# A change to a kernel

A Trainium2 kernel in Tile. Each change is traced through the code before it is run; then its result is given, and at the end why.

## The inputs

From the reference program:

~~~python
D_MODEL = 1024
BATCH = 1
SEQ = 1024
DEPTH = 2
DEC_BATCH = 8
DEC_SEQ = 8
PAST_LEN = 8192
PAGE_SIZE = 128
N_MIXERS = 2
N_CONV_LAYERS = (DEPTH + 1) // 2
N_RWKV_LAYERS = DEPTH // 2
CONV_WIDTH = 31
CONV_STATE = CONV_WIDTH - 1
RWKV_HEAD = 64
RWKV_HEADS = D_MODEL // RWKV_HEAD
DECAY_LORA = 64
AAA_LORA = 64
MV_LORA = 32
GATE_LORA = 160
LNX_EPS = 64e-5
MEM_LEN = 256
XA_HEADS = 4
XA_HEAD_DIM = D_MODEL // XA_HEADS
D_FF = 4 * D_MODEL
RMS_EPS = 1e-6
LN_EPS = 1e-5
L2_EPS = 1e-12
kernel_name = 'hybrid_conformer_rwkv7_memxattn_step'
_first_inputs = setup_inputs
_narrow_inputs = setup_inputs
~~~

The reference program's inputs, by name, type and shape:

~~~text
x_prompt: float32 [1, 1024, 1024]
x_sample: float32 [8, 8, 1024]
mem_prompt: float32 [1, 256, 1024]
cache_mem_k: float32 [2, 8, 256, 4, 256]
cache_mem_v: float32 [2, 8, 256, 4, 256]
state_conv: float32 [1, 8, 30, 1024]
state_shift: float32 [1, 8, 1024]
state_wkv: float32 [1, 8, 16, 64, 64]
norm_g: float32 [2, 3, 1024]
final_g: float32 [1024]
cv_w_in: float32 [1, 1024, 2048]
cv_b_in: float32 [1, 2048]
cv_w_dw: float32 [1, 31, 1024]
cv_b_dw: float32 [1, 1024]
cv_ln_g: float32 [1, 1024]
cv_ln_b: float32 [1, 1024]
cv_w_out: float32 [1, 1024, 1024]
cv_b_out: float32 [1, 1024]
rw_mix: float32 [1, 6, 1024]
rw_w_r: float32 [1, 1024, 1024]
rw_w_k: float32 [1, 1024, 1024]
rw_w_v: float32 [1, 1024, 1024]
rw_w_o: float32 [1, 1024, 1024]
rw_w0: float32 [1, 1024]
rw_w1: float32 [1, 1024, 64]
rw_w2: float32 [1, 64, 1024]
rw_a0: float32 [1, 1024]
rw_a1: float32 [1, 1024, 64]
rw_a2: float32 [1, 64, 1024]
rw_v0: float32 [0, 1024]
rw_v1: float32 [0, 1024, 32]
rw_v2: float32 [0, 32, 1024]
rw_g1: float32 [1, 1024, 160]
rw_g2: float32 [1, 160, 1024]
rw_k_k: float32 [1, 1024]
rw_k_a: float32 [1, 1024]
rw_r_k: float32 [1, 16, 64]
rw_lnx_g: float32 [1, 1024]
rw_lnx_b: float32 [1, 1024]
xa_w_q: float32 [2, 1024, 1024]
xa_w_kv: float32 [2, 1024, 2048]
xa_w_o: float32 [2, 1024, 1024]
mlp_w_up: float32 [2, 1024, 4096]
mlp_w_down: float32 [2, 4096, 1024]
~~~

## The kernel

This version passes the check below. Parts that the changes do not touch are left out, as marked.

~~~python
import math
from contextlib import ExitStack
import concourse.bass as bass
import concourse.tile as tile
from concourse import mybir
F32 = mybir.dt.float32
I32 = mybir.dt.int32
F32R = mybir.dt.float32r
AF = mybir.ActivationFunctionType
ALU = mybir.AluOpType
AX = mybir.AxisListType
PSUM = bass.MemoryType.PSUM
DRAM = bass.MemoryType.DRAM
ADD, SUB, MUL, MAX = ALU.add, ALU.subtract, ALU.mult, ALU.max
P = 128
D = 1024
NC8 = D // P
SEQ = 1024
NSEQ = 8
DSEQ = 8
NT = SEQ + NSEQ * DSEQ
PARTS = [(0, 512, [(0, 256), (256, 256)]), (512, 576, [(0, 288), (288, 288)])]
# ... lines 23 to 28 left out
L2_MIN = 1e-24
DECAY = math.exp(-0.5)
GUESS, STEPS = float(0x5F376908), (1.5008789, 1.5000006)
VEC = {}
# ... lines 33 to 36 left out
    VEC[_n] = (_off, _w)
    _off += _w
NVEC = _off
CON = {}
# ... lines 41 to 44 left out
    CON[_n] = (_off, _w)
# ... lines 46 to 52 left out
class Stream:
# ... lines 54 to 60 left out
    def pool(self, ctx, name, bufs=1, **k):
        return ctx.enter_context(self.tc.tile_pool(name=self.name + name, bufs=bufs, reuse_waits="tile", side=self.side, **k))
# ... lines 63 to 66 left out
        self.bufs = TMP.get(self.name + name, TMP[self.name])
        self.ps = self.pool(ctx, "ps" + name, space=PSUM)
    def bank(self, tag="d"):
        if tag not in self.banks:
            tag = "d"
        return self.ps.tile([P, 512], F32, tag=tag, name=self.name + "_" + tag, bufs=self.banks[tag])
# ... lines 73 to 77 left out
    def put(self):
        if self.due:
            dst, wt = self.due
            self.nc.sync.dma_start(out=dst, in_=wt[:, 1].bitcast(F32))
            self.due = None
    def load(self, src, cols=1024, rows=P, lo=None, slot=None, share=None):
        self.put()
        if slot is None:
            slot = self.ring[self.turn % len(self.ring)]
            self.turn += 1
        if lo == "whole":
            pool, tag, n = slot
            wt = pool.tile([P, 2, 1024], F32, tag=tag, name="wf", bufs=n)
            self.nc.sync.dma_start(out=wt[:rows, 0, :cols], in_=src)
            return wt
        pool, tag, n = self.raw
        raw = pool.tile([P, 1024], F32, tag=tag, name="raw", bufs=n)
        self.nc.sync.dma_start(out=raw[:rows, :cols], in_=src)
        pool, tag, n = slot
        wt = pool.tile([P, 2, 1024], F32R, tag=tag, name="wt", bufs=n)
        if share is not None and self.part:
            self.nc.scalar.copy(wt[:, 0], raw)
            self.nc.sync.dma_start(out=wt[:, 1].bitcast(F32), in_=share)
            return wt
        self.loads += 1
        if self.every and self.loads % self.every == 0:
            lo = self.nc.gpsimd
        self.split(wt[:rows, 0, :cols], wt[:rows, 1, :cols], raw[:rows, :cols], lo)
        if share is not None:
            self.due = share, wt
        return wt
    def weights(self, srcs):
        return Weights(self, srcs)
    def prod(self, out, terms):
        last = len(terms) - 1
        for i, (wh, wl, mh, ml) in enumerate(terms):
            self.nc.tensor.matmul(out, lhsT=wh, rhs=mh, start=(i == 0), stop=False)
            self.nc.tensor.matmul(out, lhsT=wh, rhs=ml, start=False, stop=False)
            self.nc.tensor.matmul(out, lhsT=wl, rhs=mh, start=False, stop=(i == last))
class Weights:
    def __init__(self, stream, srcs):
        self.stream, self.srcs, self.tiles = stream, list(srcs), []
        self.more(1)
    def more(self, used):
        while self.srcs and len(self.tiles) + used < self.stream.deep:
            self.tiles.append(self.stream.load(*self.srcs.pop(0)))
    def take(self, k):
        while len(self.tiles) < k:
            self.tiles.append(self.stream.load(*self.srcs.pop(0)))
        t, self.tiles = self.tiles[:k], self.tiles[k:]
# ... lines 128 to 131 left out
def body(tc, nc, es, a, o):
    def pool(ctx, name, bufs=1, **k):
        return ctx.enter_context(tc.tile_pool(name=name, bufs=bufs, reuse_waits="tile", **k))
    const = pool(es, "const")
    dram = es.enter_context(tc.tile_pool(name="dram", bufs=1, space=DRAM))
    vec = const.tile([P, NVEC], F32, name="vec")
    nc.sync.dma_start(out=vec, in_=a["vec"])
    def col(name, c):
        off = VEC[name][0] + c
        return vec[:, off:off + 1]
    def con_tile(pool, name):
        off, w = CON[name]
        t = pool.tile([P, w], F32, name="c_" + name, tag="c_" + name)
        nc.sync.dma_start(out=t, in_=a["con"][:, off:off + w])
        return t
    ident = con_tile(const, "ident")
    means = con_tile(const, "means")
    epsv = const.tile([P, 1], F32, name="epsv")
    nc.vector.memset(epsv, LNX_EPS)
    last = const.tile([P, NC8], F32, name="last")
    hist = const.tile([P, NC8, HIST], F32, name="hist")
# ... lines 153 to 158 stand in the diff
    RAW = (rawp, "raw", RAWS)
    xt = [None, None]
    def use_part(ctx, s, name):
        n = PARTS[s.part][1]
        s.use_ring([(s.pool(ctx, "ring" + name), "w", RING.get(s.name + name, 2))])
        hp = s.pool(ctx, "part" + name)
        s.x1 = hp.tile([P, NC8, 1 + n], F32, name="x" + s.name + name)
        s.x = xt[s.part] = s.x1[:, :, 1:]
        s.hp = hp
    def pair(s):
        return [s.hp.tile([P, NC8, PARTS[s.part][1]], F32R, tag=t, name=t + s.name) for t in ("hA", "hB")]
    def load_x(part, src, tiles=None):
        for t0, n in tiles or PARTS[part][2]:
            nc.sync.dma_start(out=xt[part][:, :, t0:t0 + n], in_=src[:, :, t0:t0 + n])
    def rsqrt(pool, v):
        y, t = (pool.tile([P, v.shape[1]], F32, tag=n, name=n, bufs=2) for n in ("ny", "nt"))
        nc.vector.tensor_scalar(out=y.bitcast(I32), in0=v.bitcast(I32), scalar1=-0.5, scalar2=GUESS, op0=MUL, op1=ADD)
        for c in STEPS:
            nc.vector.scalar_tensor_tensor(out=t, in0=y, scalar=-0.5, in1=v, op0=MUL, op1=MUL)
            nc.vector.tensor_mul(t, t, y)
            nc.vector.scalar_tensor_tensor(out=v if c == STEPS[-1] else y, in0=t, scalar=c, in1=y, op0=ADD, op1=MUL)
    def groups(n):
        return [(g, slice(g * P, min(n, g * P + P)), min(n - g * P, P)) for g in range(-(-n // P))]
    def rstd(s, sums, n, eps):
        ps = s.bank("nm")
        v = s.tmp.tile([P, 3], F32, tag="nv", name="nv", bufs=2)
        if n % P:
            nc.gpsimd.memset(v[:, n // P:], 1.0)
        for g, ts, m in groups(n):
            srcs = sums(ts)
            for i, src in enumerate(srcs):
# ... lines 190 to 192 left out
        for g, ts, m in groups(n):
            nc.tensor.matmul(ps[:, P + g * P:P + g * P + m], lhsT=v[:m, g:g + 1].broadcast_to([m, P]), rhs=ident[:m, :m],
# ... lines 195 to 200 left out
    def norm_steps(s, x, gname, g0, emit, tiles):
        for t0, n in tiles:
            acc = s.small("acc")
            for c in range(NC8):
                sq = acc if c == 0 else s.small("sq")
                nc.scalar.activation(sq[:, :n], x[:, c, t0:t0 + n], AF.Square)
                if c:
                    nc.vector.tensor_add(acc[:, :n], acc[:, :n], sq[:, :n])
            yield 3
            rs = rstd(s, lambda ts: [acc[:, ts]], n, RMS_EPS)
            yield 2
            for c in range(NC8):
                emit(c, t0, n, x[:, c, t0:t0 + n], col(gname, g0 + c), rs[:, :n])
# ... lines 214 to 220 left out
    def wide(wt, h, tt, K=8):
        t0, n = tt
        return [(wt[:, 0, k * P:k * P + P], wt[:, 1, k * P:k * P + P], h[0][:, k, t0:t0 + n], h[1][:, k, t0:t0 + n])
                for k in range(K)]
    def gemm(s, weights, h, tiles, evac, last=0):
        for m0, k in [(m, 1) for m in range(NC8 - last)] + [(NC8 - last, last)] * (last > 0):
            wts = weights.take(k)
            for t0, n in tiles:
                for m, wt in enumerate(wts, m0):
                    ps = s.bank()
# ... lines 231 to 238 left out
    def memory(s, h, l):
# ... lines 240 to 248 left out
        for e in range(8):
# ... lines 250 to 252 left out
            sb = s.small("ev")
# ... lines 254 to 257 left out
        for eh in range(2):
            ps = [s.bank() for _ in range(2)]
            for kp in range(4):
                wt, = weights.take(1)
                for mt in range(2):
                    for k in (2 * kp, 2 * kp + 1):
                        lh, ll = (t[:, k, mt * P:mt * P + P] for t in (mh, ml))
# ... lines 265 to 269 left out
            for mt in range(2):
                for h2 in range(2):
                    sb = s.small("ev")
                    nc.scalar.copy(sb[:, :256], ps[mt][:, h2 * 256:h2 * 256 + 256])
                    e0 = eh * 512 + h2 * 256
                    nc.sync.dma_start(out=o["mem_v"][l, mt, :, e0:e0 + 256], in_=sb[:, :256])
                    nc.sync.dma_start(out=kvs[l, 2 * eh + h2, :, 512 + mt * 256:768 + mt * 256], in_=sb[:, :256])
    def convolve(s, cq, part):
        p0, np_, tiles = PARTS[part]
# ... lines 279 to 388 left out
    def conv_out(s, part, h):
        _, np_, tiles = PARTS[part]
        weights = s.weights([(a["cv_w_out"][m], 1024, P) for m in range(8)])
        z = xt[part]
        for t0, n in tiles:
# ... lines 394 to 400 left out
            for c in range(NC8):
                zc = z[:, c, t0:t0 + n]
                nc.vector.tensor_sub(zc, zc, mean[:, :n])
                sq = acc if c == 0 else s.small("sq")
# ... lines 405 to 423 left out
    def attention(s, ap, l, part, h, deep, kv_slot, nmask=1):
        _, np_, tiles = PARTS[part]
# ... lines 426 to 431 left out
        for t0, n in tiles:
# ... lines 433 to 479 left out
        if samples is not None:
            sq = ap.tile([P, NC8, 2, 64], F32R, tag="sq2", name="sq2")
# ... lines 482 to 540 left out
        def s_out(b):
# ... lines 542 to 544 left out
            for hp in range(2):
                vt, = caches.take(1)
                for h2 in range(2):
                    for j in range(2):
                        c0 = j * 512 + h2 * 256
# ... lines 550 to 552 left out
        def s_done():
# ... lines 554 to 558 left out
            for c in range(NC8):
                nc.tensor.transpose(pt[:, c], so[:, c * P:c * P + P], ident[:64, :64])
            s.split(oA[:, :, samples:samples + 64], oB[:, :, samples:samples + 64], pt)
        todo = []
        if samples is not None:
# ... lines 564 to 566 left out
        for hd in range(4):
            kv = s.load(kvs[l, hd], slot=kv_slot)
            for t0 in blocks:
                yield from unit(hd, t0, kv)
                for _ in range(min(per, len(todo))):
# ... lines 572 to 574 left out
        if samples is not None:
# ... lines 576 to 578 left out
    def mlp(s, l, part, h, u):
        x, (_, np_, tiles) = xt[part], PARTS[part]
# ... lines 581 to 584 left out
        for b in range(8):
            for m in range(4):
                wt, = weights.take(1)
                for t0, n in tiles:
                    ps = s.bank()
# ... lines 590 to 597 left out
            for q0 in range(0, 4, k):
                wts = weights.take(k)
                for t0, n in tiles:
                    for q, wt in enumerate(wts, q0):
                        for m2 in range(2):
                            ps = s.bank()
# ... lines 604 to 609 left out
    def projections(s, ctx, part, h):
        p0, np_, tiles = PARTS[part]
        x = xt[part]
        nc.sync.dma_start(out=xs[part], in_=x)
        keep = s.x1
# ... lines 615 to 620 left out
        hp = s.pool(ctx, "pj")
        ks = keep[:, :, 513:].rearrange("p c (b s) -> p c b s", b=NSEQ)
        if part == 0:
            nc.gpsimd.memset(keep[:, :, 0:1], 0.0)
            nc.gpsimd.tensor_copy(last, keep[:, :, np_])
        else:
            s0 = hp.tile([P, NC8, NSEQ], F32, name="s0")
            nc.sync.dma_start(out=s0, in_=a["st_shift"])
            sh = hp.tile([P, NC8, 9], F32, name="sh")
            nc.gpsimd.tensor_copy(keep[:, :, 0], last)
            nc.gpsimd.tensor_copy(sh[:, :, 0:1], keep[:, :, 512:513])
            nc.gpsimd.tensor_copy(sh[:, :, 1:], ks[:, :, :, DSEQ - 1])
            nc.sync.dma_start(out=o["shift"], in_=sh)
# ... lines 634 to 642 stand in the diff
        if part:
            before = hp.tile([P, NC8, NSEQ, DSEQ], F32, name="before")
            for c in range(NC8):
                nc.gpsimd.tensor_copy(before[:, c, :, 1:], ks[:, c, :, :DSEQ - 1])
            nc.gpsimd.tensor_copy(before[:, :, :, 0], s0)
        def mixed(t, i, c, t0, n):
            n1 = min(n, 512 - t0)
            k = i * 8 + c
            nc.scalar.activation(t[:, :n], keep[:, c, 1 + t0:1 + t0 + n], AF.Copy, scale=rest[:, k:k + 1])
            nc.vector.scalar_tensor_tensor(out=t[:, :n1], in0=keep[:, c, t0:t0 + n1], scalar=col("mix", k), in1=t[:, :n1],
                                           op0=MUL, op1=ADD)
            if n1 < n:
                nc.vector.scalar_tensor_tensor(out=t[:, n1:n], in0=before[:, c].rearrange("p b s -> p (b s)"),
                                               scalar=col("mix", k), in1=t[:, n1:n], op0=MUL, op1=ADD)
        def mix(i, tt):
            t0, n = tt
# ... lines 659 to 663 left out
        def hidden(i, names, acts):
            c0, w = lora1[names[0]][0], max(P, sum(lora1[n][1] for n in names))
            first = {"h": w - P}
            for t0, n in tiles:
                banks = [s.bank("hd") for _ in names]
                for c in range(NC8):
                    w1 = hp.tile([P, 160], F32, tag="w1", name="w1", bufs=2)
                    nc.sync.dma_start(out=w1[:, :w], in_=a["lora1"][:, c, c0:c0 + w])
                    hc = hp.tile([P, s.width], F32, tag="hc", name="hc", bufs=2)
                    mixed(hc, i, c, t0, n)
                    for ps, nm in zip(banks, names):
                        m = first.get(nm, 0)
                        nc.tensor.matmul(ps[:, :n], lhsT=w1[:, m:m + P], rhs=hc[:, :n], start=(c == 0),
                                         stop=(c == NC8 - 1))
                    if c < NC8 - 1:
                        yield cost(n, len(names))
                for ps, nm, act in zip(banks, names, acts):
                    k = lora1[nm][1]
                    ts = slice(t0, t0 + n)
                    t = s.small("ev")
                    rows = slice(P - k, P) if nm in first else slice(0, k)
                    nc.scalar.activation(t[:k, :n], ps[rows, :n], act)
                    if k < P:
                        s.split(hid[nm][:k, ts], hid[nm][k:2 * k, ts], t[:k, :n])
                        if k == 32:
                            nc.scalar.copy(hid[nm][2 * k:3 * k, ts], t[:k, :n])
                    else:
                        s.split(lg[:, 0, ts], lg[:, 1, ts], t[:, :n])
# ... lines 692 to 698 stand in the diff
                nc.sync.dma_start(out=raw[q * k:q * k + k, :P], in_=lora2[name][:, m * P:m * P + P])
            nc.scalar.copy(w2[:n * k, 0], raw[:n * k, :P])
            if k == 32:
                lo = w2[64:96, 0]
                nc.vector.tensor_tensor(lo, raw[64:96, :P], lo.bitcast(F32), SUB)
# ... lines 704 to 710 stand in the diff
        def lora(names, slot):
            for m in range(NC8):
                todo = [t for n in names for t in second(n, m)]
                for t0, n in tiles:
                    ps = s.bank()
                    for q, (wt, mv) in enumerate(todo):
                        nc.tensor.matmul(ps[:, :n], lhsT=wt, rhs=mv[:, t0:t0 + n], start=(q == 0),
                                         stop=(q == len(todo) - 1))
                    t = s.small("st")
# ... lines 720 to 728 stand in the diff
                for tt in tiles:
                    t0, n = tt
                    for m, wt in enumerate(wts, m0):
                        ps = s.bank()
# ... lines 733 to 751 stand in the diff
        weights = s.weights([(a["rw_w"][3, m], 1024, P) for m in range(8)])
        for t0, n in tiles:
            for c in range(NC8):
                t = hp.tile([P, 288], F32, tag="yl", name="yl", bufs=2)
                nc.sync.dma_start(out=t[:, :n], in_=yg[part][:, c, t0:t0 + n])
                s.split(h[0][:, c, t0:t0 + n], h[1][:, c, t0:t0 + n], t[:, :n])
                yield .5
        yield from gemm(s, weights, h, tiles, adder(part), 2)
    def final(s, part):
        p0, _, tiles = PARTS[part]
# ... lines 762 to 766 left out
    def pace(first, second):
        gens, clock, waits, done = [first, second], [0.0, 0.0], [None, None], set()
        while gens[0] or gens[1]:
            ready = [i for i in range(2) if gens[i] and (waits[i] is None or waits[i] in done)]
# ... lines 771 to 774 left out
            c = next(gens[i], "end")
# ... lines 776 to 785 left out
    def ahead(gen, by):
        while True:
            with tc.high_priority(by):
                c = next(gen, "end")
# ... lines 790 to 795 left out
    def scaled(gen, by):
        for c in gen:
            yield c if isinstance(c, str) else by * (1.0 if c is None else c)
# ... lines 799 to 801 left out
    sA.part, sB.part = 0, 1
# ... lines 803 to 814 left out
    def att_layer(s, l, **k):
        with ExitStack() as ph:
            s.phase(ph, f"a{l}", **(dict(d=2, sa=2) if s.part else dict(d=4)))
            ap = s.pool(ph, f"at{l}")
            yield from attention(s, ap, l, s.part, pair(s), 1, (ap, "kv", 1))
    def mlp_layer(s, l):
        with ExitStack() as ph:
            s.phase(ph, f"m{l}", d=4 if s.part or l == 0 else 4)
            u = s.pool(ph, f"u{l}").tile([P, 2, 4, PARTS[s.part][1]], F32R, name="u")
# ... lines 824 to 828 left out
    def rwkv_in(s):
        with ExitStack() as ph:
            yield from projections(s, ph, s.part, pair(s))
    def rwkv_scan(s, chunks):
        with ExitStack() as ph:
            run = scan(tc, nc, a, o, s, ph, state, env)
            yield from scaled(ahead(run(chunks), SCAN_AHEAD), SCAN_COST[s.part])
    def rwkv_out(s):
# ... lines 837 to 843 stand in the diff
            use_part(ph, s, "0")
            load_x(0, a["x"][:, :, :512])
            yield from prior(conv_layer(s), "convA")
            yield "memory"
            yield from prior(att_layer(s, 0), "att0A")
            yield "att0!"
            yield from prior(mlp_layer(s, 0), "mlp0A")
            yield "mlp0!"
# ... lines 852 to 894 left out
AHEAD = dict()
# ... lines 896 to 903 left out
ON_ACT = ()
RING = dict()
MEM_START = 0.0
NORM_AHEAD = 0
WHOLE = (True, True)
MEM_COST = 3.0
MEM1 = True
SCAN_AHEAD = 1000
# ... lines 912 to 922 stand in the diff
    cn = s.pool(ph, "scon")
    wk = s.pool(ph, "swk")
    def bank(tag):
        return sps.tile([P, 512], F32, tag=tag, name="p_" + tag, bufs=2 if tag == "pp" else 1)
    shared, turns = bank("half"), [0]
    def half():
        turns[0] += 1
        return shared[:, turns[0] % 2 * 256:turns[0] % 2 * 256 + 256]
    bones = con_tile(cn, "bones")
    masks = {n: con_tile(cn, n) for n in ("strict_p", "incl_p", "pair16", "sel", "sel32") +
             (("strict_s", "incl_s", "rowseq") if s.part else ())}
    sel = masks["sel"]
    def filled(shape, name, value):
        t = cn.tile(shape, F32, name=name)
        nc.gpsimd.memset(t, value)
# ... lines 938 to 1021 stand in the diff
        Aq = new([P, 8, 2, 64], "Aq")
        ms, mi = (masks[n + kind].unsqueeze(1).broadcast_to([P, 4, 64]) for n in ("strict", "incl"))
        for q in range(2):
            cs = slice(4 * q, 4 * q + 4)
            pas = [bank("pp").rearrange("p (c w) -> p c w", c=4) for _ in heads]
            for i in range(4):
                for (h, hs), pa in zip(heads, pas):
                    nc.tensor.matmul(pa[:, i], lhsT=bk[hs, 4 * q + i].rearrange("p j t -> p (j t)"),
                                     rhs=ar[hs, 4 * q + i].rearrange("p j t -> p (j t)"), start=True, stop=True)
            for (h, hs), pa in zip(heads, pas):
                nc.scalar.copy(at[hs, cs], pa[:64, :, :64])
                nc.vector.tensor_tensor(Aak[64:, cs, h], pa[64:, :, :64], ms[64:], MUL)
                nc.vector.tensor_tensor(Aq[:, cs, h], pa[:, :, 64:], mi, MUL)
                yield
        UV = new([P, 8, 2, 64], "UV")
        pv = bank("pp")
        for q in range(4):
            nc.tensor.transpose(pv[:, q * P:q * P + P], v[:, q * P:q * P + P], ident)
        for i in range(2):
            nc.scalar.copy(UV[64:, i::2].rearrange("p c h t -> p c (h t)"),
                           pv[64 * i:64 * i + 64].rearrange("p (c w) -> p c w", c=4))
        yield
        BK = new([P, 8, 2, 64], "BK")
        for q in range(2):
            pb = bank("pp")
            for i in range(4):
                nc.tensor.transpose(pb[:, i * P:i * P + P], bk[:, 4 * q + i].rearrange("p j t -> p (j t)"), ident)
            nc.scalar.copy(BK[:, 4 * q:4 * q + 4].rearrange("p c h t -> p (c h t)"), pb)
            yield
        pav = bank("pp")
        for c in range(8):
            for h, hs in heads:
                nc.tensor.matmul(pav[hs, c * 64:c * 64 + 64], lhsT=Aak[64:, c, h], rhs=UV[64:, c, h], start=True, stop=True)
# ... lines 1055 to 1065 stand in the diff
        return x.rearrange("p k (i j) -> p k i j", j=16)[:, :, :, :b]
    def invert(at, tt, deep):
        nc.scalar.copy(dg[:, :8], at[:, :, :32])
        for q in (1, 3):
            nc.scalar.copy(dg[quads[q], :8], at[quads[q], :, 32:])
        dt = new([P, 32], "dt")
        nc.vector.transpose(dt, d32)
        nc.vector.reciprocal(dt, dt)
        d = new([P, 16], "d16")
        nc.vector.tensor_scalar(out=d, in0=dt[:, :16], scalar1=sel[:, 0:1], scalar2=None, op0=MUL)
        nc.vector.scalar_tensor_tensor(out=d, in0=dt[:, 16:], scalar=sel[:, 1:2], in1=d, op0=MUL, op1=ADD)
        W = new([P, 256], "W16").rearrange("p (t s) -> p t s", t=16)
        nc.vector.tensor_tensor(W, masks["pair16"].rearrange("p (t s) -> p t s", t=16),
                                d.unsqueeze(2).broadcast_to([P, 16, 16]), MUL)
        R = new([P, 512], "M16").rearrange("p (t x) -> p t x", t=16)
        nc.vector.transpose(R, dg.rearrange("p i (b t) -> p t (i b)", b=2))
        A = new([P, 272], "A16")
        A3 = A[:, :256].rearrange("p (t s) -> p t s", t=16)
        nc.vector.tensor_scalar(out=A3, in0=R[:, :, :16], scalar1=sel[:, 0:1], scalar2=None, op0=MUL)
        nc.vector.scalar_tensor_tensor(out=A3, in0=R[:, :, 16:], scalar=sel[:, 1:2], in1=A3, op0=MUL, op1=ADD)
        T = new([P, 272], "T16")
        nc.vector.tensor_tensor(T[:, :256], A[:, :256], W.rearrange("p t s -> p (t s)"), MUL)
        T3 = T[:, :256].rearrange("p (t s) -> p t s", t=16)
        nc.vector.tensor_tensor(T3, T3, d.unsqueeze(1).broadcast_to([P, 16, 16]), MUL)
        nc.vector.tensor_copy(T.rearrange("p (t s) -> p t s", t=16)[:, :, 0], d)
        for b in (2, 4, 8) if deep else (2, 4):
            yield
            k = 8 // b
            M = new([P, 512], "M16")[:, :k * b * b * b].rearrange("p (k i c j) -> p k i c j", k=k, i=b, c=b)
            Y = new([P, 64], "Y16")[:, :k * b * b].rearrange("p (k i c) -> p k i c", k=k, i=b)
            for in0, in1, out in ((diag_block(A, b, 1, 0), diag_block(T, b, 0, 0), Y),
                                  (diag_block(T, b, 1, 1), Y, diag_block(T, b, 1, 0))):
                for q in range(k):
                    nc.vector.tensor_tensor(M[:, q], in0[:, q].unsqueeze(2).broadcast_to([P, b, b, b]),
                                            in1[:, q].rearrange("p j c -> p c j").unsqueeze(1).broadcast_to([P, b, b, b]),
                                            MUL)
                nc.vector.tensor_reduce(out=out, in_=M, axis=AX.X, op=ADD)
        ts = new([P, 512], "M16").rearrange("p (t j s) -> p t j s", t=16, j=2)
        nc.vector.tensor_tensor(ts, T[:, :256].rearrange("p (t s) -> p t s", t=16).unsqueeze(2).broadcast_to(
            [P, 16, 2, 16]), masks["sel32"].rearrange("p (j s) -> p j s", j=2).unsqueeze(1).broadcast_to(
                [P, 16, 2, 16]), MUL)
        td = new([P, 16, 32], "td")
        nc.vector.transpose(td.rearrange("p i (b t) -> p t (i b)", b=2), ts.rearrange("p t j s -> p t (j s)"))
        td = td[:, :8]
        def iv():
            return half().rearrange("p (i t) -> p i t", i=8)
        if deep:
            T = new([P, 8, 32], "T32")
# ... lines 1114 to 1126 left out
            T = new([P, 8, 32], "T32")
# ... lines 1128 to 1130 left out
            for i in range(8):
                for h in range(2):
                    nc.tensor.matmul(px[quads[2 * h + 1], i], lhsT=at[quads[2 * h], i, 32:], rhs=T[quads[2 * h], i],
                                     start=True, stop=True)
            X = new([P, 256], "W16").rearrange("p (i t) -> p i t", i=8)
# ... lines 1136 to 1151 left out
    def solve(w, pz, cs, n):
        UV = w["UV"]
        Z = new([P, n, 64], f"Z{n}")
        nc.vector.tensor_add(Z, pz[:, :, :64], w["AV"][:, cs])
# ... lines 1156 to 1158 left out
                nc.tensor.matmul(pz[s, g, 64:128], lhsT=w["tt"][s, c], rhs=Z[s, g], start=True, stop=True)
# ... lines 1160 to 1162 left out
    def step(w, y, S):
        UV = w["UV"]
# ... lines 1165 to 1167 left out
                nc.tensor.matmul(pz[s, i], lhsT=w["ar"][s, i, 0], rhs=S[s, i], start=True, stop=True)
        Z = new([P, 8, 64], "Z8")
        nc.vector.tensor_add(Z, pz, w["AV"])
        yield
        pu = v3(bank("pz"))
        for i in range(8):
            for h, s in heads:
                nc.tensor.matmul(pu[s, i], lhsT=w["tt"][s, i], rhs=Z[s, i], start=True, stop=True)
        nc.vector.tensor_copy(UV[:64, :, 0], pu[:64])
        nc.scalar.copy(UV[:64, :, 1], pu[64:])
        for q in range(2):
            py = half()
            for i in range(4):
                for h, s in heads:
                    nc.tensor.matmul(py[s, i * 64:i * 64 + 64], lhsT=S[s, 4 * q + i], rhs=w["ar"][s, 4 * q + i, 1],
                                     start=(i == 0), stop=False)
            for i in range(4):
                for h, s in heads:
                    nc.tensor.matmul(py[s, i * 64:i * 64 + 64], lhsT=UV[:, 4 * q + i, h], rhs=w["Aq"][:, 4 * q + i, h],
                                     start=False, stop=(i == 3))
            nc.scalar.copy(y[:, 256 * q:256 * q + 256], py)
        pz = v3(bank("pz"))
        for i in range(8):
            for h, s in heads:
                nc.tensor.matmul(pz[s, i], lhsT=w["BK"][:, i, h], rhs=UV[:, i, h], start=True, stop=True)
        nc.vector.tensor_add(S, pz, S)
        nc.vector.tensor_tensor(S, S, w["pcs"].unsqueeze(2).broadcast_to([P, 8, 64]), MUL)
    def step_samples(w, y, q):
        UV, cs = w["UV"], slice(4 * q, 4 * q + 4)
        S0 = []
        for c in range(8)[cs]:
            t = v3(w512())
            nc.sync.dma_start(out=t, in_=a["st_wkv"][:, c])
            S0.append(t)
        py = bank("pp").rearrange("p (c i t) -> p c i t", c=4, i=2)
        for g, c in enumerate(range(8)[cs]):
            for b in range(NSEQ):
                ts = slice(DSEQ * b, DSEQ * b + DSEQ)
                for h, s in heads:
                    nc.tensor.matmul(py[s, g, :, ts], lhsT=S0[g][s, b], rhs=w["ar"][s, c, :, ts], start=True, stop=True)
        zt = new([P, 256], "W16").rearrange("p (c t) -> p c t", c=4)
# ... lines 1209 to 1211 left out
        pz = bank("pz").rearrange("p (g x) -> p g x", g=4)
        for g in range(4):
            for h, s in heads:
                nc.tensor.matmul(pz[s, g, :64], lhsT=zt[s, g], rhs=ident[s, s], start=True, stop=True)
        yield from solve(w, pz, cs, 4)
        for g, c in enumerate(range(8)[cs]):
            ps = bank("pp")
            for h, s in heads:
                um = v3(w512())
                nc.vector.tensor_tensor(um, UV[:, c, h:h + 1].broadcast_to([P, NSEQ, 64]),
                                        masks["rowseq"].unsqueeze(2).broadcast_to([P, NSEQ, 64]), MUL)
                nc.tensor.matmul(ps[s], lhsT=w["BK"][:, c, h], rhs=flat(um), start=True, stop=True)
            S1 = S0[g]
            nc.vector.tensor_add(flat(S1), flat(S1), ps)
            nc.gpsimd.tensor_tensor(S1, S1, w["pcs"][:, c].unsqueeze(2).broadcast_to([P, NSEQ, 64]), MUL)
            nc.sync.dma_start(out=o["wkv_s"][c], in_=S1)
            yield
        pu = bank("pp")
        for g, c in enumerate(range(8)[cs]):
            for h, s in heads:
                nc.tensor.matmul(pu[s, g * 64:g * 64 + 64], lhsT=UV[:, c, h], rhs=w["Aq"][:, c, h], start=True, stop=True)
        nc.vector.tensor_add(y[:, 256 * q:256 * q + 256], y[:, 256 * q:256 * q + 256], pu[:, :256])
    def finish(w, y):
        chunk = w["chunk"]
        py = bank("pz")
        nc.tensor.matmul(py, lhsT=bones, rhs=y, start=True, stop=True)
        nc.vector.scalar_tensor_tensor(out=y, in0=py, scalar=-1.0 / 64, in1=y, op0=MUL, op1=ADD)
        yield
        rs = w512("rs")
        nc.scalar.activation(rs, y, AF.Square, scale=1.0 / 8)
        py = bank("pz")
        nc.tensor.matmul(py, lhsT=bones, rhs=rs, start=True, stop=True)
# ... lines 1244 to 1256 stand in the diff
        w["tt"] = tts[n % 2]
        yield from invert(w["at"], w["tt"], w["chunk"] is not None)
        yield
    def rest(w):
        chunk = w["chunk"]
        y = w512("y")
        if chunk is None:
            for i in range(2):
                yield from step_samples(w, y, i)
                yield
        else:
            if chunk == 0:
# ... lines 1269 to 1273 left out
            if chunk == 15:
# ... lines 1275 to 1278 left out
    def together(*gens):
        ret, left = None, list(gens)
        while left:
            for g in list(left):
                try:
                    yield next(g)
                except StopIteration as e:
                    left.remove(g)
                    if g is gens[-1]:
                        ret = e.value
        return ret
    def run(chunks):
# ... lines 1291 to 1305 stand in the diff
            if chunk is not None:
                gens.append(prep(chunk))
            w = yield from together(*gens)
            inverted, ready = ready, w if chunk is not None else None
    return run
_OUTS = {
    "y": (P, NC8, NT),
    "mem_k": (2, NC8, P, 256),
# ... lines 1314 to 1320 left out
def _constants():
# ... lines 1322 to 1329 left out
    c = {
        "ident": np.eye(P),
        "ident2": np.concatenate([np.eye(64)] * 2),
        "means": np.full((P, P), 1.0 / D),
        "bones": (r[:, None] // 64) == (r[None] // 64),
# ... lines 1335 to 1338 left out
        "pair16": np.broadcast_to(pair.reshape(1, 256), (P, 256)),
# ... lines 1340 to 1342 left out
        "colseq": np.broadcast_to(((np.arange(8)[:, None]) == (t // 8)[None]).reshape(1, 512), (P, 512)),
        "rst_p": np.broadcast_to((np.arange(512) % 64 != 0)[None], (P, 512)),
        "rst_s": np.broadcast_to((np.arange(512) % 8 != 0)[None], (P, 512)),
    }
    return np.ascontiguousarray(np.concatenate([c[n].astype(np.float32) for n in CON], axis=1))
def _layout(i):
# ... lines 1349 to 1359 left out
    v = {
# ... lines 1361 to 1364 left out
        "mix": vecs(i["rw_mix"]), "w0": vecs(i["rw_w0"]), "a0": vecs(i["rw_a0"]), "k_k": vecs(i["rw_k_k"]),
        "k_a": vecs(i["rw_k_a"]), "r_k": vecs(i["rw_r_k"]), "lnx_g": vecs(i["rw_lnx_g"]), "lnx_b": vecs(i["rw_lnx_b"]),
    }
    kv = i["xa_w_kv"]
    xs = i["x_sample"].reshape(NSEQ * DSEQ, D)
    out = {
        "vec": np.concatenate([v[n] for n in VEC], axis=1),
        "con": _constants(),
# ... lines 1373 to 1394 left out
def _unlayout(r):
# ... lines 1396 to 1400 left out
    ws = r["wkv_s"].reshape(NC8, 2, 64, NSEQ, 64).transpose(3, 0, 1, 4, 2).reshape(NSEQ, 16, 64, 64)
# ... lines 1402 to 1431 left out
~~~

## The check

Each version is built for the chip and then run in the instruction-level simulator with its race detector on. The run must end, and the outputs must be finite and agree with the reference within bounds. A version can fail by a data race, a semaphore race, a deadlock, NaN or inf, wrong values, a read of memory that it has not written, or a refusal by the build. The simulator fills memory that was never written with NaN and refuses most reads of bytes that still belong to an earlier tile. Tile gives a tile its slot at its first write; tiles of one tag take their slots in the order in which the code first writes them, while other ready work may be reordered; a deadlock over slots is found when the kernel is built.

## Change 1, to the kernel above

~~~diff
--- before.py
+++ after.py
@@ -153,6 +153,9 @@
     kvs = dram.tile([2, 4, P, 1024], F32, name="kvs")
     xs = [dram.tile([P, NC8, n], F32, name=f"xs{i}") for i, (_, n, _) in enumerate(PARTS)]
     scr = [[dram.tile([P, 6, n], F32, name=f"scr{i}_{m}") for m in range(NC8)] for i, (_, n, _) in enumerate(PARTS)]
+    tls = [[dram.tile([P, 7, n], F32, name=f"tls{i}_{m}") for m in range(NC8)] for i, (_, n, _) in enumerate(PARTS)]
+    sums = [const.tile([P, NC8, n], F32, name=f"sums{i}") for i, n in enumerate((8, 9))]
+    ends = [const.tile([P, NC8, n], F32, name=f"ends{i}") for i, n in enumerate((8, 16))]
     low = [[dram.tile([P, 1024], F32, name=f"low{i}_{m}") for m in range(NC8)] for i in range(3)]
     yg = [dram.tile([P, NC8, n], F32, name=f"yg{i}") for i, (_, n, _) in enumerate(PARTS)]
     rawp = pool(es, "raw")
@@ -634,9 +637,9 @@
         lora1 = {"w": (0, 64), "a": (64, 64), "g": (128, 128), "h": (256, 32)}
         lora2 = {"w": a["w2"], "a": a["a2"], "g": a["g2"][:128], "h": a["g2"][128:]}
         weights = s.weights([(a["rw_w"][i, m], 1024, P, None, None, low[i][m]) for i in range(3) for m in range(NC8)])
-        one, lh = (hp.tile([P, np_], F32R, name=f"l{n}") for n in "wh")
+        lw, la, lh = (hp.tile([P, np_], F32R, name=f"l{n}") for n in "wah")
         lg = hp.tile([P, 2, np_], F32R, name="lg")
-        hid = {"w": one, "a": one, "h": lh}
+        hid = {"w": lw, "a": la, "h": lh}
         rest = hp.tile([P, 48], F32, name="rest")
         nc.vector.tensor_scalar(out=rest, in0=vec[:, VEC["mix"][0]:VEC["mix"][0] + 48], scalar1=-1.0, scalar2=1.0, op0=MUL,
                                 op1=ADD)
@@ -692,7 +695,7 @@
                 yield cost(n, len(names))
         def second(name, m):
             raw = hp.tile([P, 160], F32, tag="raw1", name="raw2", bufs=2)
-            w2 = hp.tile([P, 2, P], F32R, tag="w2", name="w2", bufs=2)
+            w2 = hp.tile([P, 2, P], F32R, tag="w2", name="w2", bufs=3)
             k = lora1[name][1]
             n = {32: 3, 64: 2, 128: 1}[k]
             for q in range(n):
@@ -704,7 +707,7 @@
                 return [(w2[:96, 0], lh[:96])]
             nc.vector.tensor_tensor(w2[:, 1], raw[:, :P], w2[:, 0].bitcast(F32), SUB)
             if k == 64:
-                return [(w2[:, 0], one), (w2[:, 1], one)]
+                return [(w2[:, 0], hid[name]), (w2[:, 1], hid[name])]
             return [(w2[:, 0], lg[:, 0]), (w2[:, 0], lg[:, 1]), (w2[:, 1], lg[:, 0])]
         def store(t, m, slot, t0, n):
             nc.scalar.dma_start(out=scr[part][m][:, slot, t0:t0 + n], in_=t[:, :n])
@@ -720,9 +723,82 @@
                     if slot == 5:
                         nc.scalar.copy(t[:, :n], ps[:, :n])
                     else:
-                        nc.scalar.activation(t[:, :n], ps[:, :n], AF.Sigmoid, bias=col("w0" if slot == 3 else "a0", m))
+                        nc.scalar.activation(t[:, :n], ps[:, :n], AF.Sigmoid, bias=col("w0" if slot == 0 else "a0", m))
                     store(t, m, slot, t0, n)
                     yield cost(n, len(names))
+        half, pieces = (192, (0, 3, 6)) if part else (256, (0, 4))
+        ld = hp.tile([P, 7, half], F32, name="ld")
+        kk, t1, rst = (hp.tile([P, half], F32, name=n) for n in ("kk", "t1", "rst"))
+        ones = hp.tile([P, half // 64 * 65], F32, name="ones")
+        nc.gpsimd.memset(ones, 1.0)
+        if part:
+            tail = hp.tile([P, NSEQ * 9], F32, name="tail")
+            nc.gpsimd.memset(tail, 1.0)
+        bones = con_tile(hp, "bones")
+        less = hp.tile([P, NC8], F32, name="less")
+        nc.vector.tensor_scalar(out=less, in0=vec[:, VEC["k_a"][0]:VEC["k_a"][0] + 8], scalar1=-1.0, scalar2=None, op0=MUL)
+        off = CON["rst_p"][0]
+        nc.sync.dma_start(out=rst, in_=a["con"][:, off:off + half])
+        if part:
+            off = CON["rst_s"][0]
+            last_rst = hp.tile([P, half], F32, name="last_rst")
+            nc.gpsimd.tensor_copy(last_rst[:, :128], rst[:, :128])
+            nc.sync.dma_start(out=last_rst[:, 128:], in_=a["con"][:, off:off + 64])
+        def runs(t, c0):
+            n = min(8 - c0, half // 64) * 64
+            got = [t[:, :n].rearrange("p (c t) -> p c t", t=64)]
+            return got + [t[:, n:half].rearrange("p (c t) -> p c t", t=DSEQ)] if n < half else got
+        cuts = [ones[:, :half // 64 * 65].rearrange("p (c t) -> p c t", t=65)]
+        if part:
+            cuts += [cuts[0][:, :2], tail[:].rearrange("p (c t) -> p c t", t=9)]
+        def stage(m, c0):
+            nch = half // 64
+            tail_in = c0 + nch > 8
+            e_runs = cuts[1:] if tail_in else cuts[:1]
+            w, r, ag, k, v, g, bo = (ld[:, i] for i in range(7))
+            nc.scalar.activation(kk, k, AF.Copy, scale=col("k_k", m))
+            nc.scalar.activation(t1, k, AF.Square, scale=col("k_k", m))
+            ps = s.bank()
+            for i in range(nch):
+                for hs in (slice(0, 64), slice(64, P)):
+                    nc.tensor.matmul(ps[hs, i:i + 1], lhsT=t1[hs, 64 * i:64 * i + 64], rhs=bones[hs, hs][:, :1],
+                                     start=True, stop=True)
+            nc.vector.tensor_scalar_max(sums[part][:, m, c0:c0 + nch], ps[:, :nch], L2_MIN)
+            nc.vector.tensor_tensor_scan(out=w, data0=last_rst if tail_in else rst, data1=w, initial=0.0, op0=MUL, op1=ADD)
+            for e, l in zip(e_runs, runs(w, c0)):
+                nc.scalar.activation(e[:, :, 1:], l, AF.Exp, scale=-DECAY)
+            nc.scalar.activation(w, w, AF.Exp, scale=DECAY)
+            yield .3
+            nc.scalar.activation(t1, ag, AF.Identity, scale=col("k_a", m), bias=less[:, m:m + 1])
+            nc.vector.scalar_tensor_tensor(out=ag, in0=kk, scalar=-1.0, in1=ag, op0=MUL, op1=MUL)
+            nc.vector.scalar_tensor_tensor(out=t1, in0=t1, scalar=1.0, in1=k, op0=ADD, op1=MUL)
+            nc.vector.scalar_tensor_tensor(out=bo, in0=r, scalar=col("r_k", m), in1=t1, op0=MUL, op1=MUL)
+            nc.gpsimd.tensor_tensor(ag, ag, w, MUL)
+            nc.gpsimd.tensor_tensor(k, t1, w, MUL)
+            for i, (e, l, x1, x2, x3) in enumerate(zip(e_runs, (64, DSEQ), runs(r, c0), runs(kk, c0), runs(w, c0))):
+                e0, e1 = (8, 16) if i else (c0, min(8, c0 + nch))
+                nc.gpsimd.tensor_copy(ends[part][:, m, e0:e1], e[:, :, l])
+                nc.gpsimd.tensor_tensor(x1, x1, e[:, :, 1:], MUL)
+                nc.vector.tensor_tensor(x3, x2, e[:, :, :l], MUL)
+            yield .3
+            ps = s.bank()
+            nc.tensor.matmul(ps[:, :half], lhsT=bones, rhs=bo, start=True, stop=True)
+            nc.vector.tensor_tensor(bo, v, ps[:, :half], MUL)
+            nc.vector.scalar_tensor_tensor(out=bo, in0=bo, scalar=col("lnx_b", m), in1=g, op0=ADD, op1=MUL)
+            nc.scalar.activation(g, g, AF.Copy, scale=col("lnx_g", m))
+            yield .3
+        def staged():
+            old = None
+            for m in range(NC8):
+                yield 0
+                for c0 in pieces:
+                    if old is not None:
+                        nc.sync.dma_start(out=old, in_=ld)
+                    ts = slice(64 * c0, 64 * c0 + half)
+                    nc.sync.dma_start(out=ld[:, :6], in_=scr[part][m][:, :, ts])
+                    yield from stage(m, c0)
+                    old = tls[part][m][:, :, ts]
+            nc.sync.dma_start(out=old, in_=ld)
         def project(slot, after, *sides):
             for m0, k in ((0, 2), (2, 1), (3, 1), (4, 1), (5, 1), (6, 2)):
                 wts = weights.take(k)
@@ -733,19 +809,23 @@
                         s.prod(ps[:, :n], wide(wt, h, tt))
                         t = s.small("st")
                         nc.scalar.copy(t[:, :n], ps[:, :n])
-                        store(t, m, (slot + 1) % 3, t0, n)
+                        store(t, m, (1, 3, 4)[slot], t0, n)
                         yield cost(n)
                         for side in sides:
                             yield next(side, 0)
+                    if slot == 2 and m0 and tt == tiles[-1]:
+                        for _ in range(1 + 3 * len(pieces)):
+                            yield next(tiles_of, 0)
                     if m0 == 6 and after is not None:
                         yield from mix(after, tt)
         for tt in tiles:
             yield from mix(0, tt)
-        yield from project(0, 2, hidden(1, "w", [AF.Tanh]))
-        yield from project(1, 3, hidden(5, "gh", [AF.Sigmoid, AF.Sigmoid]), lora("w", 3))
-        yield from project(2, None, hidden(4, "a", [AF.Copy]), lora("gh", 5))
+        tiles_of = staged()
+        yield from project(0, 2, hidden(1, "w", [AF.Tanh]), hidden(4, "a", [AF.Copy]))
+        yield from project(1, 3, hidden(5, "gh", [AF.Sigmoid, AF.Sigmoid]), lora("w", 0))
+        yield from project(2, None, lora("a", 2), lora("gh", 5))
         s.put()
-        yield from lora("a", 4)
+        yield from tiles_of
     def mixer_out(s, hp, part, h):
         _, np_, tiles = PARTS[part]
         load_x(part, xs[part])
@@ -837,7 +917,7 @@
         with ExitStack() as ph:
             s.phase(ph, "wo", d=4)
             yield from mixer_out(s, s.pool(ph, "yl"), s.part, pair(s))
-    env = dict(con_tile=con_tile, col=col, vec=vec, yg=yg, ident=ident, epsv=epsv, scr=scr)
+    env = dict(con_tile=con_tile, col=col, vec=vec, yg=yg, ident=ident, epsv=epsv, tls=tls, sums=sums, ends=ends)
     def first():
         s = sA
         with ExitStack() as ph:
@@ -912,11 +992,11 @@
 CONV_COST = 0.96
 TMP = dict(A=dict(acc=2, sq=2, rs=2, h=2, sg=2, ev=2, dl=2, st=2), B=dict(h=2, sg=2, ev=2, sq=2), Bp=dict(dl=2, st=2), Bm0=dict(sg=2))
 PE_PAIRS = (4, 3)
-BUF = dict(w=5, bon=2, at=2, ar=2, Aq=2, UV=2, AV=2, BK=2, v=2, pcs=3)
+BUF = dict(w=5, ld=3, at=2, Aq=2, UV=2, AV=2, BK=2, v=2, pcs=3)
 def scan(tc, nc, a, o, s, ph, kept, env):
     state, states = kept
     con_tile, col, vec = (env[n] for n in ("con_tile", "col", "vec"))
-    yg, ident, epsv, scr = (env[n] for n in ("yg", "ident", "epsv", "scr"))
+    yg, ident, epsv, tls, sums, ends = (env[n] for n in ("yg", "ident", "epsv", "tls", "sums", "ends"))
     heads = [(h, slice(64 * h, 64 * h + 64)) for h in range(2)]
     quads = [slice(32 * q, 32 * q + 32) for q in range(4)]
     sps = s.pool(ph, "ps_scan", space=PSUM)
@@ -938,84 +1018,33 @@
         return t
     tts = [filled([P, 8, 64], f"tt{i}", 0.0) for i in range(2)]
     Y32 = filled([P, 8, 32], "Y32", 0.0)
-    E65 = filled([P, 8, 65], "E65", 1.0)
     dg = filled([P, 16, 32], "dgz", 0.0)
     d32 = filled([P, 32], "d32", 1.0)
     def new(shape, tag, bufs=1):
         return wk.tile(shape, F32, tag=tag, name=tag, bufs=(BUF if s.part else {**BUF, "w": 4}).get(tag, bufs))
-    def load_con(name, tag):
-        off, w = CON[name]
-        masks[name[:3]] = t = new([P, w], tag)
-        nc.sync.dma_start(out=t, in_=a["con"][:, off:off + w])
     def w512(tag="w"):
         return new([P, 512], tag)
     def v3(t):
         return t.rearrange("p (c t) -> p c t", c=8)
     def flat(t):
         return t.rearrange("p c t -> p (c t)")
-    def bvec(name):
-        off, _ = VEC[name]
-        return vec[:, off:off + 8].unsqueeze(2).broadcast_to([P, 8, 64])
     def load(dst, c, slots):
         part, t0 = (1, 512) if c is None else (c // 8, c % 8 * 64)
         for m in range(NC8):
-            nc.sync.dma_start(out=dst[..., m * 64:m * 64 + 64], in_=scr[part][m][:, slots, t0:t0 + 64])
+            nc.sync.dma_start(out=dst[:, m], in_=tls[part][m][:, slots, t0:t0 + 64])
     def prep(chunk):
         sam = chunk is None
         kind = "_s" if sam else "_p"
-        ld = new([P, 4, 512], "ld")
-        load(ld, chunk, slice(1, 5))
-        r, k, ws, ag = (ld[:, i] for i in range(4))
+        part, n = (1, 8) if sam else (chunk // 8, chunk % 8)
+        ld = new([P, 8, 4, 64], "ld")
+        load(ld, chunk, slice(0, 4))
+        ar, bk = ld[:, :, :2], ld[:, :, 2:]
         v = w512("v")
-        load(v, chunk, 0)
-        ar = new([P, 8, 2, 64], "ar")
-        bk = new([P, 8, 2, 64], "bk")
-        kk = w512()
-        nc.vector.tensor_tensor(v3(kk), v3(k), bvec("k_k"), MUL)
-        sq = w512()
-        nc.scalar.activation(sq, kk, AF.Square)
-        L = ws
-        nc.vector.tensor_tensor_scan(out=L, data0=masks["rst"], data1=ws, initial=0.0, op0=MUL, op1=ADD)
-        if sam:
-            E = w512()
-            nc.scalar.activation(E, L, AF.Exp, scale=-DECAY)
-        else:
-            E = E65
-            nc.scalar.activation(E[:, :, 1:], v3(L), AF.Exp, scale=-DECAY)
-        En = L
-        nc.scalar.activation(En, L, AF.Exp, scale=DECAY)
-        if sam:
-            pcs = new([P, 8, 8], "pcss")
-            nc.gpsimd.tensor_copy(pcs, E.rearrange("p (c b s) -> p c b s", c=8, b=8)[:, :, :, 7])
-            e4, k4 = (t.rearrange("p (c b s) -> p c b s", c=8, b=8) for t in (E, kk))
-            a4 = ar[:, :, 0].rearrange("p c (b s) -> p c b s", b=8)
-            nc.vector.tensor_tensor(a4[:, :, :, 1:], k4[:, :, :, 1:], e4[:, :, :, :7], MUL)
-            nc.vector.tensor_copy(a4[:, :, :, 0], k4[:, :, :, 0])
-        else:
-            pcs = new([P, 8], "pcs")
-            nc.gpsimd.tensor_copy(pcs, E[:, :, 64])
-            nc.gpsimd.tensor_tensor(ar[:, :, 0], v3(kk), E[:, :, :64], MUL)
-        t1 = w512()
-        nc.vector.scalar_tensor_tensor(out=v3(t1), in0=v3(ag), scalar=-1.0, in1=bvec("k_a"), op0=ADD, op1=MUL)
-        bp = ag
-        nc.vector.scalar_tensor_tensor(out=bp, in0=kk, scalar=-1.0, in1=ag, op0=MUL, op1=MUL)
-        nc.gpsimd.tensor_tensor(bk[:, :, 0], v3(bp), v3(En), MUL)
-        km = t1
-        nc.vector.scalar_tensor_tensor(out=km, in0=t1, scalar=1.0, in1=k, op0=ADD, op1=MUL)
-        nc.gpsimd.tensor_tensor(ar[:, :, 1], v3(r), v3(E) if sam else E[:, :, 1:], MUL)
-        nc.gpsimd.tensor_tensor(bk[:, :, 1], v3(km), v3(En), MUL)
-        rk = w512()
-        t = w512()
-        nc.gpsimd.tensor_tensor(v3(t), v3(r), bvec("r_k"), MUL)
-        nc.vector.tensor_tensor(rk, t, km, MUL)
+        load(v3(v), chunk, 4)
+        pcs = ends[part][:, :, 8:] if sam else ends[part][:, :, n]
         yield
-        ss = bank("pp")
-        for q in range(4):
-            nc.tensor.matmul(ss[:, 2 * q:2 * q + 2], lhsT=sq[:, q * P:q * P + P], rhs=bones[:, ::64], start=True, stop=True)
-        d4 = d32[:, :16].rearrange("p (q c i) -> p q c i", c=2, i=2)
-        for cp, ps in heads:
-            for h, hs in heads:
-                nc.vector.tensor_scalar_max(d4[hs, :, cp], ss[ps, h:8:2].unsqueeze(2).broadcast_to([64, 4, 2]), L2_MIN)
+        d4 = d32[:, :16].rearrange("p (c i) -> p c i", i=2)
+        nc.vector.tensor_copy(d4, sums[part][:, :, n].unsqueeze(2).broadcast_to([P, 8, 2]))
         yield
         at = new([P, 8, 64], "at")
         Aak = new([P, 8, 2, 64], "Aak")
@@ -1055,11 +1084,7 @@
         AV = new([P, 8, 64], "AV")
         nc.scalar.copy(flat(AV), pav)
         yield
-        sb = bank("pp")
-        nc.tensor.matmul(sb, lhsT=bones, rhs=rk, start=True, stop=True)
-        bon = w512("bon")
-        nc.vector.tensor_tensor(bon, v, sb, MUL)
-        return dict(chunk=chunk, ar=ar, at=at, Aq=Aq, UV=UV, AV=AV, BK=BK, bon=bon, pcs=pcs)
+        return dict(chunk=chunk, ar=ar, at=at, Aq=Aq, UV=UV, AV=AV, BK=BK, pcs=pcs)
     def diag_block(t, b, r, c):
         off = (r * 16 + c) * b
         x = t.rearrange("p (k x) -> p k x", k=8 // b)[:, :, off:off + 16 * b]
@@ -1244,13 +1269,11 @@
         yield
         nc.scalar.activation(rs, py, AF.Ln, bias=epsv)
         nc.scalar.activation(rs, rs, AF.Exp, scale=-0.5)
-        gg = w512("gg")
-        load(gg, chunk, 5)
+        gb = new([P, 8, 2, 64], "gb")
+        load(gb, chunk, slice(5, 7))
         nc.gpsimd.tensor_mul(y, y, rs)
-        nc.gpsimd.tensor_tensor(v3(y), v3(y), bvec("lnx_g"), MUL)
-        nc.gpsimd.tensor_tensor(v3(y), v3(y), bvec("lnx_b"), ADD)
-        nc.gpsimd.tensor_add(y, y, w["bon"])
-        nc.gpsimd.tensor_mul(y, y, gg)
+        nc.gpsimd.tensor_mul(v3(y), v3(y), gb[:, :, 0])
+        nc.gpsimd.tensor_add(v3(y), v3(y), gb[:, :, 1])
         part, t0 = (1, 512) if chunk is None else (chunk // 8, chunk % 8 * 64)
         nc.sync.dma_start(out=yg[part][:, :, t0:t0 + 64], in_=v3(y))
     def inverse(n, w):
@@ -1291,15 +1314,11 @@
         chunks = list(chunks)
         n, ready, inverted = 0, None, None
         if chunks[0] is None:
-            load_con("rst_s", "rst")
             w = yield from prep(None)
-            load_con("rst_p", "rst")
             ready = yield from together(inverse(0, w), prep(chunks[1]))
             yield from together(rest(w), inverse(1, ready))
             n, chunks, ready, inverted = 2, chunks[2:], None, ready
             ready = yield from prep(chunks.pop(0))
-        else:
-            load_con("rst_p", "rst")
         for chunk in chunks + [None, None]:
             gens = ([rest(inverted)] if inverted else []) + ([inverse(n, ready)] if ready else [])
             n += bool(ready)
~~~

### Trace

1. The hunks, in order.
- Body: DRAM `tls`, and const tiles `sums` (8 and 9 columns per m) and `ends` (8 and 16).
- `projections`: `la` splits from `lw`. `w2` goes to 3 buffers, and `second` uses `hid[name]`. The `w0` bias moves to slot 0.
- New `ld`, `kk`, `t1`, `rst`, `ones`, `tail`, `bones`, `less`, `last_rst`, `runs`, `stage` and `staged`.
- `project`: stores go to `(1, 3, 4)[slot]`, it advances `tiles_of`, and the sides are reordered.
- `env` carries the new tiles.
- `scan`: BUF gets `ld=3` and loses `ar` and `bon`; `E65`, `load_con`, `bvec` go. `load` and `prep` read `tls`, `sums`, `ends`.
- `finish` uses `gb`, and `run` drops the `rst` loads.

2. Slot map of `scr`. `lora("w", 0)` writes 0, project 0 writes 1 (r), `lora("a", 2)` writes 2, project 1 writes 3 (k), project 2 writes 4 (v), and `lora("gh", 5)` writes 5. `stage` unpacks `w, r, ag, k, v, g, bo` as 0..6, which agrees. The bias test `slot == 0` picks w0, and slot 2 picks a0.

3. Does `staged` read `scr[m]` before it is written in program order? `project` steps each side once per (tile, m), so 16 times. `lora` yields once per (m, tile), after its `store`. After m0=2 there have been 6 steps, so m=0..2 of "a" and "gh" are stored, and v for m=0..2. The first advance is `1 + 3 * len(pieces)` steps. One m has `yield 0` plus three per piece, so exactly m=0 is handled. m0=3, 4, 5, 6 handle m=1, 2, 3, 4, whose sides are complete for at least m=3, 4, 5, 7. `yield from tiles_of` then takes m=5..7 after all 16 steps. No early read.

4. Are the hidden layers complete before their lora? `hidden` yields 7 times inside c and once after the evacuation, 8 per tile, 16 in all. "w" and "a" finish in project 0, and "gh" in project 1. `lora("w")` starts in project 1, the others in project 2. With `la` separate from `lw`, "a" no longer overwrites what `lora("w")` reads. Closed.

5. Banks and slots across yields. In project 0 two `hidden` generators hold one "hd" bank each. The "gh" generator, with two names, already holds two in the old code. Both finish tile 0 on step 8, and the next banks are asked for on step 9. `w2`: "a" holds one and "gh" holds two (the g and h calls), three live. For m=1 the first new tile is a's, whose old one was last read on the preceding step. Three buffers cover it. `stage` takes one bank, reads it out and yields only afterwards, so it holds none across a yield.

6. The norm sums. `ps[hs, i:i+1]` is K=64 channels of one head by 64 tokens, against a column of ones `bones[hs, hs][:, :1]`. The result lies on partition (head, token), column chunk. The old code reached that placement through `ss[ps, h:8:2]` into `d4[hs, :, cp]`. The two heads use different row tiles in one bank. Can they collide? Head 0 writes quadrants 0-1 and head 1 quadrants 2-3, and the Trainium skill's PSUM page has different quadrants of one bank run clean. Each product has start=True with no accumulation, so cleared bits lose nothing. `sums[part][:, m, c0:c0 + nch]`: part 1, c0=6, nch=3 gives 6..8, inside 9. `prep` reads column 8 for the samples.

7. The cuts, by hand. Part 0: half 256, `ones` 260 columns as 4 by 65, `runs` one list of 4 by 64. Part 1, c0=3: n = min(5,3)*64 = 192 = half, one list. Part 1, c0=6: n = 128, lists of 2 by 64 and 8 by 8. `cuts[1:]` is `cuts[0][:, :2]` and `tail` as 8 by 9. Column 0 stays 1.0, because only `[:, :, 1:]` is rewritten. `ends` takes column 64, or 8 for samples, into 6..7 and 8..15, all 16 columns over the pieces. `last_rst` is 128 columns of prompt resets and 64 of `rst_s`; token 384 is a multiple of 64. Closed.

8. The algebra and the in-place order. `w` becomes the cumulative sum L and is read into e before it becomes exp(DECAY*L). `ag` and `k` are multiplied by `w` before x3 overwrites it with kk*e. `bo` reads r before x1 scales it. `less` = -k_a gives (a-1)*k_a, then `(t1+1)*k`. Slots 0..3 hold the old ar0, ar1, bk0, bk1. Slot 5 is g*lnx_g and slot 6 is (bonus+lnx_b)*g. `bo` reads g before `g` is scaled. `finish` computes y*rs*slot5 + slot6, equal to the old result.

9. Is `ld` safe with one buffer? The store `out=old, in_=ld` is issued before the next load. Issue order gives no completion order for DMAs per the Trainium skill's DMA page, but both touch the same tile, and Tile turns that write-after-read into a wait. Column 6 is written over all of half before each store. After the last piece the final store follows the loop, and `yield from tiles_of` exhausts the generator.

10. `scan` lifetimes. `ld` holds ar and bk. At most rest, inverse and prep each hold one, so three buffers are enough. `w` keeps five on part 1: four S0 and one `um`. `ld[:, m]` is [P,4,64], matching slots 0..3; `gb[:, m]` is [P,2,64], matching 5..6; `v3(v)[:, m]` is [P,64].

11. `d32` is one tile. Does prep overwrite it before the previous invert reads it? `inverse` stands before `prep` in `gens`, and reads d32 in `nc.vector.transpose(dt, d32)` before its first yield. `prep` writes it after its own first yield, one round later. Closed.

12. Operand legality. GpSimd touches only SBUF in the new lines. Vector reads one PSUM input, `ps`, at a time. Activations take [P,1] scale and bias. `zip` in `stage` stops at the shorter `e_runs`.

13. Space. `hp` on part 0 grows by 7168+3072+1040+512+32+2048+1024 = 14896 bytes, and on part 1 by about 13.4 KB; const grows by about 1.3 KB. In scan, 24 KiB of `ld` and 4 KiB of `gb` replace 8 KiB of `ld`, 8 of `ar`, 4 of `bk`, 4 of `bon` and about 6 of `rst`, `gg`, `E65`. The total of all pools cannot be formed from the printed lines.

14. Weighing. The riskiest new access is `staged` reading `scr[part][m]` while project 2 and its sides are still filling it. The gate `m0 and tt == tiles[-1]`, with `1 + 3 * len(pieces)` steps, keeps it at least two tiles behind. No fault was found in order, slots or arithmetic. The open risk is space in `hp`. The forecast is a pass.

Verdict before the run: it passes the check (chance of passing: 81 in 100).

### Result

The version passed the check. It also gave the right result on a Trainium2 chip.

## Why change 1 passed

A near version produced NaN or inf:

~~~text
NonfiniteError: scr0_4_77 has 98304 nan elements, 50%
~~~

From that version to this one:

~~~diff
--- before.py
+++ after.py
@@ -814,5 +814,5 @@
                         for side in sides:
                             yield next(side, 0)
-                    if slot == 2 and m0:
+                    if slot == 2 and m0 and tt == tiles[-1]:
                         for _ in range(1 + 3 * len(pieces)):
                             yield next(tiles_of, 0)
~~~

The riskiest access is the load in `staged`, `in_=scr[part][m][:, :, ts]`. It takes six slots, while slots 2 (`lora("a", 2)`), 4 (v) and 5 (`lora("gh", 5)`) of the same tile are still being stored by project 2 and its sides. Tile orders a read after writes that precede it in the code, and it cannot wait for a write that comes later. So the code's order decides, a rule seen in the code and the message.

`tt == tiles[-1]` gives one advance per group: m0=2, 3, 4, 5, 6 handle m=0, 1, 2, 3, 4. At m0=2 the sides have made 6 steps, enough for m=0..2. The rest runs after project 2.

The near version drops that condition and advances once per tile. m0=2 then handles m=0 and 1, m0=3 handles m=2 and 3, and m0=4 on tile (0, 256) handles m=4. At that point v and both loras (9 steps) have stored only the first 256 columns of m=4. The second piece, columns 256 to 511, reads 128·6·256 = 196608 elements. Three of six slots are unwritten there, 128·3·256 = 98304, exactly the message's count for `scr0_4` and 50% of the elements that this load reads.

The trace in hindsight. The forecast was right. Step 3 decided it: it counted side steps against the `staged` advances and found every m complete, and the near run shows what that gate prevents. Step 14 names the same condition as the risk.

Step 6 supports itself loosely: "different quadrants of one bank run clean" is measured on the PSUM page for pairs of two different engines. For two row tiles the page quotes AWS that they may not access one bank at the same time, and measures errors only within one bank × quadrant. The right result on the chip shows no harm in that run.

The byte sums of step 13 recount to 14896 and 13388, and the pass settles its space doubt, which rested on left-out lines.

To carry over. When a consumer generator is interleaved with the producers of its DRAM tiles, count for each advance which tiles and columns every producer has already stored in code order, including the group where the consumer catches up.
